# A change to a kernel

A Trainium2 kernel in raw Bass. Each change is traced through the code before it is run; then its result is given, and at the end why.

## The inputs

From the reference program:

~~~python
D_MODEL = 1024
BATCH = 1
SEQ = 256
DEPTH = 2
EPS = 1e-6
ROPE_THETA = 10000.0
NEG_INF = -1e30
D_FF = 2816
N_BRANCH = 3
MIX_WIDTH = 512
MLA_HEADS = 8
MLA_Q_RANK = 256
MLA_KV_RANK = 128
MLA_NOPE = 64
MLA_ROPE = 32
MLA_V = 64
MLA_QK = MLA_NOPE + MLA_ROPE
ATTN_BLOCK_Q = 128
GDN_HEADS = 4
GDN_DK = 128
GDN_DV = 128
GDN_CONV = 4
GDN_CHUNK = 64
MOBA_HEADS = 8
MOBA_DH = 64
MOBA_BLOCK = 256
MOBA_TOPK = 3
MOBA_QCHUNK = 64
IN_SPLITS = (
    MLA_Q_RANK,
    MLA_KV_RANK,
    MLA_ROPE,
    GDN_HEADS * GDN_DK,
    GDN_HEADS * GDN_DK,
    GDN_HEADS * GDN_DV,
    GDN_HEADS,
    GDN_HEADS,
    GDN_HEADS * GDN_DV,
    3 * MOBA_HEADS * MOBA_DH,
    N_BRANCH * D_MODEL,
)
D_IN = sum(IN_SPLITS)
SC_GROUPS = 8
SC_WIDTH = 512
SC_WIDTH_CONV = 3
CF_GROUPS = 8
CF_WIDTH = 512
CF_WIDTH_CONV = 31
EV_IN = 3 * SC_WIDTH + 2 * CF_WIDTH
EV_OUT_IN = SC_WIDTH + CF_WIDTH
LRU_HEADS = 8
LRU_WIDTH = 512
LRU_BLOCK = LRU_WIDTH // LRU_HEADS
LRU_CONV = 4
LRU_C = 8.0
def setup_inputs(seed=0):
    out = dict(first_inputs(seed))
    for name, value in second_inputs(seed + 1).items():
        if name != "x":
            out[name + "_2"] = value
    return out
def setup_inputs(seed=0):
    import zlib
    import numpy as np
    out = dict(_drawn_inputs(seed))
    spreads = {}
    factors = {'ffa_norm': 2.938,
     'mla_cq_norm': 8.0,
     'mla_ckv_norm': 8.0,
     'mla_q_norm': 8.0,
     'mla_k_norm': 8.0,
     'gdn_out_norm': 4.845,
     'moba_q_norm': 8.0,
     'moba_k_norm': 8.0,
     'ffb_norm': 3.761,
     'ev_cf_conv_b_2': 20.542,
     'ev_cf_ln_g_2': 21.388,
     'ev_cf_ln_b_2': 64.0,
     'od_lru_conv_b_2': 200.0,
     'od_lru_ba_2': 200.0,
     'od_lru_bx_2': 200.0,
     'od_q_norm_g_2': 143.672,
     'od_k_norm_g_2': 154.743,
     'ffn_conv_b_2': 64.0,
     'mix_norm_g_2': 2.86,
     'ffn_norm_g_2': 8.0,
     'od_lru_wa_2': 47.504,
     'od_lru_wx_2': 29.104,
     'od_lru_lam_2': 48.304,
     'od_lru_conv_w_2': 8.0}
    for name, (base, spread) in spreads.items():
        noise = np.random.default_rng([zlib.crc32(name.encode()), seed]).standard_normal(out[name].shape)
        drawn = base * np.exp(spread * noise) if base else spread * noise
        out[name] = jnp.asarray(drawn.astype(out[name].dtype))
    for name, factor in factors.items():
        out[name] = (out[name] * factor).astype(out[name].dtype)
    return out
~~~

## The kernel

This version passes the check below. Parts that the changes do not touch are left out, as marked.

~~~python
from contextlib import ExitStack
import numpy as np
import concourse.bass as bass
from concourse import mybir
F32 = mybir.dt.float32
F32R = mybir.dt.float32r
ACT = mybir.ActivationFunctionType
ALU = mybir.AluOpType
AX = mybir.AxisListType
PART = 128
TOK = 256
TT = TOK // PART
DM = 1024
KC = DM // PART
FF = 2816
FT = FF // PART
DEPTH = 2
EPS = 1e-6
NEG = -1e30
UC = 1024
# ... lines 21 to 26 stand in the diff
QR, KVR = 256, 128
GH, GD, GK = 4, 128, 4
CFK, SCK = 31, 3
POOL_TAPS = 9
PE_TAPS = 7
DVE_TAPS = CFK - POOL_TAPS - PE_TAPS
DG, DH, DD = 3, 4, 64
DW = DG * DH * DD
# ... lines 35 to 41 stand in the diff
    def run(name, count):
        nonlocal n
        at[name] = n
        n += count
    for l in range(DEPTH):
        run(("ffa", l), 3 * FT)
# ... lines 48 to 69 left out
def order():
# ... lines 71 to 76 left out
    def ffn(key):
# ... lines 78 to 103 left out
STREAM, POS = order()
# ... lines 105 to 111 left out
HALVED, N_HALVED = columns(
# ... lines 113 to 115 left out
WHOLE, N_WHOLE = columns(
# ... lines 117 to 121 left out
CONST, N_CONST = columns(
    [("ident", 128), ("tri", 128), ("m0", 128), ("m0t", 128), ("mt", (LEVELS - 1) * 128), ("causal", 128),
     ("cosm", TT * 32), ("sinm", TT * 32), ("cosl", TT * 16), ("sinl", TT * 16)])
LATE, N_LATE = columns([("dneg", 9 * 128), ("wa", 512), ("wx", 512)])
# ... lines 126 to 142 left out
    for step, band in ((1, j >= i), (4, (i - j) % 4 == 0), (16, (i - j) % 16 == 0)):
# ... lines 144 to 162 left out
        self.sem, self.steps, self.done = sem, {s: n for n, s in enumerate(steps)}, 0
# ... lines 164 to 187 left out
def build(nc, stream, params, consts, late_in, x_in, out):
    with ExitStack() as ctx:
        def sb(name, shape, dt=F32):
            return ctx.enter_context(nc.sbuf_tensor(name, shape, dt))
        def sem(name):
            return ctx.enter_context(nc.semaphore(name))
# ... lines 194 to 200 left out
        par = sb("par", [PART, N_HALVED + N_WHOLE])
        con = sb("con", [PART, N_CONST])
        ones = sb("ones", [PART, PART])
        nhalf = sb("nhalf", [PART, 64])
        sc = sb("sc", [PART, 512])
# ... lines 206 to 208 left out
        ps = ctx.enter_context(nc.psum_tensor("ps", [PART, 8, 512], F32))
        raw_loaded = [sem(f"raw_loaded{i}") for i in range(RAW)]
        params_loaded, gain_loaded, stored = sem("params_loaded"), sem("gain_loaded"), sem("stored")
# ... lines 212 to 217 stand in the diff
        lo_copied, gu_added = sem("lo_copied"), sem("gu_added")
        x_ready, sq_ready, stat_ready, var_ready = sem("x_ready"), sem("sq_ready"), sem("stat_ready"), sem("var_ready")
        rs_ready, diag_ready, bc_ready = sem("rs_ready"), sem("diag_ready"), sem("bc_ready")
        hn_ready, h_hi_ready, h_ready = sem("hn_ready"), sem("h_hi_ready"), sem("h_ready")
        gate_act, gu_ready, gu_hi_ready, gu_split = sem("gate_act"), sem("gu_ready"), sem("gu_hi_ready"), sem("gu_split")
        conv_in, conv_used = sem("conv_in"), sem("conv_used")
        dve_chain, act_chain, pool_chain = sem("dve_chain"), sem("act_chain"), sem("pool_chain")
        loop_chain = sem("loop_chain")
        cb_ready, conv_ready, silu_th = sem("cb_ready"), sem("conv_ready"), sem("silu_th")
        z_th, zs_ready, m_ready, gate_evac = sem("z_th"), sem("zs_ready"), sem("m_ready"), sem("gate_evac")
        scores_ready, nmax_ready, exp_done, p_ready = sem("scores_ready"), sem("nmax_ready"), sem("exp_done"), sem("p_ready")
        pt_ps, pt_ready, o_ready, o_hi, o_split = sem("pt_ps"), sem("pt_ready"), sem("o_ready"), sem("o_hi"), sem("o_split")
        merge_read, mix_ready, mix_hi, mix_split = sem("merge_read"), sem("mix_ready"), sem("mix_hi"), sem("mix_split")
        pe_ev = [Events(sem("pe_step"), PE_STEPS)]
        dve_ev = [Events(sem("dve_step"), DVE_STEPS)]
        act_ev = [Events(sem("act_step"), ACT_STEPS)]
        pool_ev = [Events(sem("pool_step"), POOL_STEPS)]
        PE, DV, AC, PO = pe_ev[0], dve_ev[0], act_ev[0], pool_ev[0]
# ... lines 236 to 239 left out
        cf_th, sc_copy, pair_read, b_read = sem("cf_th"), sem("sc_copy"), sem("pair_read"), sem("b_read")
        lru_copy, dil_copy = sem("lru_copy"), sem("dil_copy")
# ... lines 242 to 254 left out
        def half(name, i=0, n=1):
            lo, _ = HALVED[name]
            return par[:, lo + i:lo + i + n]
        def whole(name, i=0, n=1):
            lo, _ = WHOLE[name]
# ... lines 260 to 264 left out
        def bank(b, lo=0, hi=512):
            return ps[:, b, lo:hi]
        def flat(ap):
            return ap.rearrange("p a b -> p (a b)")
        def over(ap, n):
            return ap.unsqueeze(2).broadcast_to([PART, ap.shape[1], n])
        def each(ap, n):
            return ap.unsqueeze(1).broadcast_to([PART, n, ap.shape[1]])
        def reg(lo, *dims):
            n = int(np.prod(dims))
            v = arena[:, lo:lo + n]
            return v if len(dims) == 1 else v.rearrange("p (a b) -> p a b", b=dims[-1])
# ... lines 277 to 323 left out
        gflat = gates[:, :, :].rearrange("p a b -> p (a b)")
        late = gflat[:, 0:N_LATE]
# ... lines 326 to 331 stand in the diff
        csb = reg(3400, 4, TOK)
        ysc = reg(4500, 4, TOK)
        o2 = reg(5600, 8, TOK)
# ... lines 335 to 338 left out
        lx = reg(0, 4, TOK + LK - 1)
        lg = reg(1040, 4, TOK)
        xc = reg(2064, 4, TOK)
        qkv = reg(3088, TT, 3 * DW)
# ... lines 343 to 354 left out
        def _(sp):
            g0 = N_HALVED + WHOLE["ffa", 0][0]
            sp.dma_start(par[:, g0:g0 + KC], params[:, g0:g0 + KC]).then_inc(gain_loaded, 16)
            for i in range(2):
# ... lines 359 to 365 stand in the diff
            def load_ffn(n0):
# ... lines 367 to 374 stand in the diff
                        sp.wait_ge(split_ready, 3 * r + u - RAW + 1)
                        sp.dma_start(raw[:, u % RAW, :], stream[bass.ds(3 * r + u + shift, 1)].rearrange("o p n -> (o p) n")
# ... lines 377 to 384 left out
            for c in range(KC):
                sp.wait_ge(x_ready, 8 * (NORMS - 1) + c + 1)
                sp.dma_start(out[:, c, :], x[:, c, :]).then_inc(stored, 16)
            sp.wait_ge(stored, 16 * KC)
            sp.wait_ge(late_loaded, 16)
        @block.scalar
        def _(act):
            chain = [0]
            def link(ins):
                chain[0] += 1
                ins.then_inc(act_chain, 1)
                act.wait_ge(act_chain, chain[0])
            def split(u, j=0):
                if u >= UNITS:
                    return
                act.wait_ge(raw_loaded[u % RAW], 16 * (u // RAW + 1 + 2 * j))
                if u >= SLOTS:
                    act.wait_ge(unit_used, u - SLOTS + 1 + 6 * j)
                nc.scalar.activation(w_hi[:, u % SLOTS, :], raw[:, u % RAW, :], ACT.Copy).then_inc(hi_ready, 1)
            def norm(t):
                for c in range(KC):
                    act.wait_ge(x_ready, 8 * (t - 1) + c + 1)
                    nc.scalar.activation(tmp[:, c, :], x[:, c, :], ACT.Square).then_inc(sq_ready, 1)
                for c in range(KC):
                    act.wait_ge(hn_ready, 8 * before(t) + c + 1)
                    nc.scalar.activation(a_hi[:, c, :], tmp[:, c, :], ACT.Copy).then_inc(h_hi_ready, 1)
            def ffn_norm(t, gain):
                def high(c):
                    nc.scalar.activation(a_hi[:, c, :], x[:, c, :], ACT.Copy, scale=whole(gain, c)).then_inc(h_hi_ready, 1)
                def square(c):
                    nc.scalar.activation(tmp[:, c, :], x[:, c, :], ACT.Square).then_inc(sq_ready, 1)
                if t == 0:
                    act.dma_start(raw[:, 0, :], stream[0]).then_inc(raw_loaded[0], 16)
                    for i in range(2, KC // 2):
                        act.dma_start(x[:, 2 * i:2 * i + 2, :], x_in[:, 2 * i:2 * i + 2, :]).then_inc(x_loaded[i], 16)
                    act.wait_ge(consts_set, 1)
                    nc.scalar.activation(sc[:, 0:1], ones[:, 0:1], ACT.Copy)
# ... lines 422 to 433 stand in the diff
                    act.wait_ge(x_ready, 8 * (t - 1) + c + 1)
                    high(c)
                for c in range(KC):
                    square(c)
            def gating(F, p, j=0):
                act.wait_ge(gs_ready, F + 1 + 2 * j)
                nc.scalar.activation(th2[:, p, :], gus[:, p, 0:TOK], ACT.Tanh, scale=0.5).then_inc(gate_act, 1)
            def low_half(p, u_end, j=0):
                act.wait_ge(unit_used, u_end + 6 * j)
                nc.scalar.activation(glo, ps[:, 4 + 2 * p:6 + 2 * p, TOK:512], ACT.Copy).then_inc(lo_copied, 1)
            def gu_high(F, p, used, j=0):
                act.wait_ge(gu_ready, F + 1 + 2 * j)
                if used:
                    act.wait_ge(unit_used, used + 6 * j)
                nc.scalar.activation(a_hi[:, 8 + p, :], gu2[:, p, :], ACT.Copy).then_inc(gu_hi_ready, 1)
            def ffn(n0, F0, conv=False):
# ... lines 450 to 469 left out
                    return [n0 + 3 * f - 2 + i for i in range(3)]
                if n0 == POS["ffa", 1]:
# ... lines 472 to 477 stand in the diff
                    tile(3, three(3), j)
# ... lines 479 to 481 left out
            def gate_tile(l, i):
                act.wait_ge(unit_used, gate_at(l, i) + 1)
                nc.scalar.activation(gates[:, i, :], bank(6 + i % 2, 0, TOK), ACT.Tanh, scale=0.5).then_inc(gate_evac, 1)
            def exp_scores(g, scale, rs=None):
                p = g % 2
                by = (lambda e, tt: scale) if rs is None else (lambda e, tt: rs[:, 8 * tt + 2 * (g % 4) + e:8 * tt + 2 * (g % 4) + e + 1])
                neg, sums, _, _ = pair_stats(p)
                act.wait_ge(nmax_ready, g + 1)
                for e in range(2):
                    nc.scalar.activation(Pb[p][:, e, 0:128], bank(e, 0, 128), ACT.Exp, bias=neg[:, e:e + 1], scale=by(e, 0),
                                         accum_out=sums[:, e:e + 1])
                    i = nc.scalar.activation(Pb[p][:, e, 128:384], bank(e, 128, 384), ACT.Exp, bias=neg[:, 2 + e:3 + e],
                                             scale=by(e, 1), accum_out=sums[:, 2 + e:3 + e])
# ... lines 495 to 521 left out
            def mixer(l):
# ... lines 523 to 537 left out
                for p in range(6):
# ... lines 539 to 542 left out
                    for q in range(2):
                        c = 2 * p + q
                        i = nc.scalar.activation(y[:, c, :], bank((2 + p) % 6, q * TOK, (q + 1) * TOK), ACT.Copy,
                                                 scale=half(("gconv", l), GK * c + GK - 1))
# ... lines 547 to 549 left out
                    if p == 4:
# ... lines 551 to 555 left out
                        for f in range(3):
                            i = nc.scalar.activation(a_hi[:, 8 + f, :], bank(6 + f // 2, (f % 2) * TOK, (f % 2 + 1) * TOK), ACT.Copy,
                                                     scale=whole(("cgain", l), f))
# ... lines 559 to 668 left out
            def even():
# ... lines 670 to 672 left out
                def products(count):
                    for n in range(tap[0], min(tap[0] + count, 4 * POOL_TAPS)):
                        i, k = 2 * (n // (2 * POOL_TAPS)) + n % 2, CFK - POOL_TAPS + n % (2 * POOL_TAPS) // 2
                        act.wait_ge(pair_read, i + 1)
                        if n >= 8:
                            act.wait_ge(part_sum, n - 7)
                        nc.scalar.activation(tapped[:, n % 8, :], ub[:, i, k:k + TOK], ACT.Copy,
                                             scale=half("cfconv", CFK * i + k)).then_inc(tap_ready, 1)
                    tap[0] += count
                def diagonals(i):
                    for k in range(PE_TAPS):
                        e = nc.scalar.activation(wdiag[:, PE_TAPS * i + k, :], ident, ACT.Copy,
                                                 scale=half("cfconv", CFK * i + DVE_TAPS + k))
# ... lines 686 to 692 stand in the diff
                        diagonals(i)
                for i in range(4):
                    u = n0 + 8 + 2 * i
                    split(u + AHEAD); split(u + 1 + AHEAD)
                    act.wait_ge(unit_used, u + 2)
                    nc.scalar.activation(csb[:, i, :], bank((4, 5, 0, 1)[i], 0, TOK), ACT.Copy).then_inc(sc_copy, 1)
# ... lines 699 to 716 left out
                for p in range(2):
                    act.wait_ge(*DV2.at(0, f"yb{p}"))
                    nc.scalar.activation(flat(lnth[:, 2 * p:2 * p + 2, :]), flat(cf[:, 2 * p:2 * p + 2, :]), ACT.Tanh
                                         ).then_inc(*AC2.sig(0, f"lnth{p}"))
                split(e0 + 2 + AHEAD)
                for p in range(2):
                    act.wait_ge(*DV2.at(0, f"o2_{p}"))
                    nc.scalar.activation(a_hi[:, 12 + 2 * p:14 + 2 * p, :], o2[:, 4 + 2 * p:6 + 2 * p, :], ACT.Copy
# ... lines 725 to 727 left out
            def odd():
                n0 = POS["lru_in"]
# ... lines 730 to 738 stand in the diff
                act.wait_ge(lru_copy, 4)
                nc.scalar.activation(gin, lg, ACT.Square).then_inc(*AC2.sig(0, "lgsq"))
# ... lines 741 to 743 left out
                        split(d0 + i + AHEAD)
                def dil_evac(i):
# ... lines 746 to 752 stand in the diff
                dil_split(0, 1, 2, 3)
                dil_evac(0)
                act.wait_ge(*DV2.at(0, "gin"))
                nc.scalar.activation(gin, gin, ACT.Tanh, scale=0.7978845608028654).then_inc(*AC2.sig(0, "gth"))
# ... lines 757 to 762 left out
                for i in range(4):
                    q = nc.scalar.activation(thr[:, i, :], bank(6 + i // 2, (i % 2) * TOK, (i % 2 + 1) * TOK), ACT.Tanh,
                                             scale=0.5, bias=half("lru_ba", i))
# ... lines 766 to 768 left out
                for i in range(4):
                    q = nc.scalar.activation(thi[:, i, :], bank(4 + i // 2, (i % 2) * TOK, (i % 2 + 1) * TOK), ACT.Tanh,
                                             scale=0.5, bias=half("lru_bx", i))
# ... lines 772 to 789 left out
                def d_exps(h):
# ... lines 791 to 793 left out
                    for g in range(DG):
                        rs = [drs["q"][:, 12 * j + DH * g + h:12 * j + DH * g + h + 1] for j in range(TT)]
                        nc.scalar.activation(Pd[p][:, g, 0:128], bank(3 * p + g, 0, 128), ACT.Exp, bias=s[:, 0:1],
                                             scale=rs[0], accum_out=s[:, 2 + g:3 + g])
                        q = nc.scalar.activation(Pd[p][:, g, 128:384], bank(3 * p + g, 128, 384), ACT.Exp, bias=s[:, 1:2],
                                                 scale=rs[1], accum_out=s[:, 5 + g:6 + g])
# ... lines 800 to 822 left out
            def d_turned(h):
                act.wait_ge(d_ptps, h + 1)
                nc.scalar.activation(PTd[h % 2], ps[:, 3 * (h % 2):3 * (h % 2) + 3, 0:384], ACT.Copy).then_inc(d_pt, 1)
            def d_high(pair):
                act.wait_ge(d_o, pair + 1)
                nc.scalar.activation(a_hi[:, 12 + pair, :], bank(6 + pair, 0, TOK), ACT.Copy).then_inc(d_hi, 1)
            t, F = 0, 0
            for l in range(DEPTH):
                ffn_norm(t, ("ffa", l)); t += 1
                ffn(POS["ffa", l], F); F += FT
                act.wait_ge(params_loaded, 32)
                norm(t); t += 1
                mixer(l)
                ffn_norm(t, ("ffb", l)); t += 1
                ffn(POS["ffb", l], F); F += FT
# ... lines 838 to 844 stand in the diff
        @block.gpsimd
        def _(pool):
# ... lines 847 to 852 left out
            def norm(t):
                pool.wait_ge(var_ready, t + 1)
                rsqrt(sc[:, 4:6], sc[:, 2:4]).then_inc(rs_ready, 1)
# ... lines 856 to 905 left out
        def _(dve):
# ... lines 907 to 914 left out
            def link(ins):
                need(tick(ins))
            V.memset(ones[:], 1.0).then_inc(consts_set, 1)
            def split(u, j=0):
                if u >= UNITS:
                    return
                dve.wait_ge(hi_ready, u + 1 + 6 * j)
                V.tensor_tensor(w_lo[:, u % SLOTS, :], raw[:, u % RAW, :], w_hi[:, u % SLOTS, :], ALU.subtract
                                ).then_inc(split_ready, 1)
            def update(t, units, factor, gain=None):
                for c in range(KC):
                    if c < KC - 2:
                        dve.wait_ge(bank_done, 3 * (t - 1) + c // 2 + 1)
                    else:
                        dve.wait_ge(unit_used, units)
                    V.scalar_tensor_tensor(x[:, c, :], bank(c // 2, (c % 2) * TOK, (c % 2 + 1) * TOK), factor, x[:, c, :],
                                           ALU.mult, ALU.add).then_inc(x_ready, 1)
                if gain:
# ... lines 933 to 940 stand in the diff
            def variance(t, b=6):
                dve.wait_ge(stat_ready, t + 1)
                V.tensor_scalar(sc[:, 2:4], bank(b, 0, 2), 1.0 / DM, EPS, ALU.mult, ALU.add).then_inc(var_ready, 1)
            def scales(t):
                dve.wait_ge(rs_ready, t + 1)
                V.tensor_scalar(diag[:, 0:128], ident, sc[:, 4:5], None, ALU.mult)
                V.tensor_scalar(diag[:, 128:256], ident, sc[:, 5:6], None, ALU.mult).then_inc(diag_ready, 1)
                dve.wait_ge(bc_ready, t + 1)
            def gained_low(t, c, gain):
# ... lines 950 to 953 left out
                else:
                    dve.wait_ge(x_ready, 8 * (t - 1) + c + 1)
                V.scalar_tensor_tensor(a_lo[:, c, :], x[:, c, :], whole(gain, c), a_hi[:, c, :], ALU.mult, ALU.subtract
                                       ).then_inc(h_ready, 1)
            def norm(t, gain):
                variance(t)
                scales(t)
                def low(c):
                    dve.wait_ge(h_hi_ready, 8 * t + c + 1)
                    V.tensor_tensor(a_lo[:, c, :], tmp[:, c, :], a_hi[:, c, :], ALU.subtract).then_inc(h_ready, 1)
                for c in range(KC):
                    V.scalar_tensor_tensor(tmp[:, c, :], x[:, c, :], whole(gain, c), bank(7, 0, TOK), ALU.mult, ALU.mult
                                           ).then_inc(hn_ready, 1)
                    if c >= 2:
# ... lines 968 to 973 stand in the diff
                                each(rrow, 2), ALU.mult).then_inc(gs_ready, 1)
            def added(p, W, j=0):
                dve.wait_ge(lo_copied, W + 2 * j)
                V.tensor_tensor(gus[:, p, :].rearrange("p (a b) -> p a b", b=TOK), ps[:, 4 + 2 * p:6 + 2 * p, 0:TOK], glo, ALU.add
                                ).then_inc(gu_added, 1)
            def scaled(F, p, j=0):
                v = gus[:, p, :].rearrange("p (a b) -> p a b", b=TOK)
                dve.wait_ge(gu_added, wide_tiles(F) + 2 * j)
                V.tensor_tensor(v, v, each(rrow, 2), ALU.mult).then_inc(gs_ready, 1)
# ... lines 983 to 992 left out
            def ffn(n0, F0, t, conv=False):
# ... lines 994 to 1020 left out
                    return [n0 + 3 * f - 2 + i for i in range(3)]
                if n0 == POS["ffa", 1]:
# ... lines 1023 to 1031 stand in the diff
                with dve.Fori(0, (FT - 4) // 2) as j:
                    tile(2, three(2), j)
# ... lines 1034 to 1058 left out
            def score_max(g, scale, rs=None):
                neg, _, mx, _ = pair_stats(g % 2)
# ... lines 1061 to 1072 left out
            def normalise(g):
                p = g % 2
                _, sums, _, rec = pair_stats(p)
# ... lines 1076 to 1150 left out
            def mixer(l):
# ... lines 1152 to 1166 left out
                beta, sp, g = sc[:, 104:112], sc[:, 232:240], sc[:, 240:248]
# ... lines 1168 to 1315 left out
                step = [0]
# ... lines 1317 to 1415 left out
            def even():
# ... lines 1417 to 1419 left out
                link(V.memset(cx[:, :, 0:SCK - 1], 0.0))
                last = [0, 0]
                def taps(lo, hi):
                    for n in range(lo, min(hi, 4 * DVE_TAPS)):
                        pair, k, q = n // (2 * DVE_TAPS), n % (2 * DVE_TAPS) // 2, n % 2
                        i = 2 * pair + q
                        w = half("cfconv", CFK * i + k)
                        if k == 0:
                            dve.wait_ge(pair_read, i + 1)
                            last[q] = tick(V.tensor_scalar(cf[:, i, :], ub[:, i, 0:TOK], w, whole("cfbias", i), ALU.mult, ALU.add))
                        else:
# ... lines 1431 to 1444 stand in the diff
                        split(u + AHEAD)
                        u += 1
# ... lines 1447 to 1454 stand in the diff
                    for k in range(SCK):
                        for i in (2 * q, 2 * q + 1):
                            w = whole("scconv", SCK * i + k)
                            if k == 0:
                                dve.wait_ge(pair_read, 5 + i)
                                n[i] = tick(V.tensor_scalar(ysc[:, i, :], cx[:, i, 0:TOK], w, None, ALU.mult))
                            else:
                                need(n[i])
                                n[i] = tick(V.scalar_tensor_tensor(ysc[:, i, :], cx[:, i, k:k + TOK], w, ysc[:, i, :], ALU.mult, ALU.add))
# ... lines 1464 to 1471 stand in the diff
                                    ALU.subtract).then_inc(*DV2.sig(0, f"ysc_lo{q}"))
                split(b0 + AHEAD)
                taps(step, 4 * DVE_TAPS)
# ... lines 1475 to 1477 left out
                link(V.tensor_tensor(flat(cf), flat(cf), flat(cfp), ALU.add))
                dve.wait_ge(*PE2.at(0, "cfps"))
                for p in range(2):
                    v = flat(cf[:, 2 * p:2 * p + 2, :])
# ... lines 1482 to 1516 left out
                for p in range(2):
                    dve.wait_ge(*AC2.at(0, f"lnth{p}"))
                    V.scalar_tensor_tensor(flat(o2[:, 4 + 2 * p:6 + 2 * p, :]), flat(lnth[:, 2 * p:2 * p + 2, :]), 1.0,
                                           flat(cf[:, 2 * p:2 * p + 2, :]), ALU.add, ALU.mult).then_inc(*DV2.sig(0, f"o2_{p}"))
                for p in range(2):
                    dve.wait_ge(*AC2.at(0, f"o2_hi{p}"))
                    V.tensor_tensor(a_lo[:, 12 + 2 * p:14 + 2 * p, :], o2[:, 4 + 2 * p:6 + 2 * p, :], a_hi[:, 12 + 2 * p:14 + 2 * p, :],
# ... lines 1524 to 1526 left out
            def odd():
                n0 = POS["lru_in"]
# ... lines 1529 to 1539 stand in the diff
                            for i in (2 * q, 2 * q + 1):
                                w = whole("lruconv", LK * i + k)
                                if k == 0:
                                    n[i] = tick(V.tensor_scalar(xc[:, i, :], lx[:, i, 0:TOK], w, whole("lrubias", i), ALU.mult, ALU.add))
                                    continue
                                need(n[i])
                                e = V.scalar_tensor_tensor(xc[:, i, :], lx[:, i, k:k + TOK], w, xc[:, i, :], ALU.mult, ALU.add)
                                if (k, i) == (LK - 1, 3):
# ... lines 1548 to 1556 left out
                sp = sc[:, 296:300]
# ... lines 1558 to 1632 left out
                V.scalar_tensor_tensor(flat(thi), flat(gin), 0.5, flat(tqb), ALU.mult, ALU.mult).then_inc(*DV2.sig(0, "ylru"))
# ... lines 1634 to 1641 left out
                V.tensor_tensor(a_lo[:, 12 + pair, :], bank(6 + pair, 0, TOK), a_hi[:, 12 + pair, :], ALU.subtract).then_inc(d_lo, 1)
            split(0)
# ... lines 1644 to 1651 stand in the diff
            for l in range(DEPTH):
                t += 1
                ffn(POS["ffa", l], F, t - 1); F += FT
                if l == 0:
                    dve.wait_ge(params_loaded, 32)
                    V.tensor_scalar(par[:, 0:N_HALVED], par[:, 0:N_HALVED], 0.5, None, ALU.mult).then_inc(halved, 1)
                    dve.wait_ge(halved, 1)
                update(t, POS["ffa", l] + 3 * FT, 1.0)
                norm(t, ("mix", l)); t += 1
                mixer(l)
# ... lines 1662 to 1675 stand in the diff
                return nc.tensor.matmul(o, a, b, start=start, stop=stop, **k)
            def ffn_stat(t):
                if t == 0:
                    pe.wait_ge(consts_set, 1)
                    pe.wait_ge(consts_loaded, 16)
                for q in range(2):
                    pe.wait_ge(sq_sum, 2 * FFN_NORMS.index(t) + q + 1)
                    for j in range(TT):
                        i = mm(bank(5, j, j + 1), ssum[:, q, 128 * j:128 * j + 128], ones[:, 0:1], start=(q == 0 and j == 0),
                               stop=(q == 1), skip_group_check=True)
                i.then_inc(stat_ready, 1)
            def ffn_spread(t):
                pe.wait_ge(diag_ready, t + 1)
                mm(bank(5, 0, TOK), ones[:], diag[:]).then_inc(bc_ready, 1)
            def norm(t):
                for c in range(KC):
                    pe.wait_ge(sq_ready, 8 * t + c + 1)
                    for j in range(TT):
                        i = mm(bank(6, j, j + 1), tmp[:, c, 128 * j:128 * j + 128], ones[:, 0:1], start=(c == 0 and j == 0),
                               stop=(c == KC - 1), skip_group_check=True)
                i.then_inc(stat_ready, 1)
                pe.wait_ge(diag_ready, t + 1)
                mm(bank(7, 0, TOK), ones[:], diag[:]).then_inc(bc_ready, 1)
            def fm(u, o, j=0, t=None, middle=None):
                s = u % SLOTS
                pe.wait_ge(split_ready, u + 1 + 6 * j)
                for k in range(KC):
                    if t is not None:
                        pe.wait_ge(h_ready, 8 * t + k + 1)
                    if middle and k == KC // 2:
                        middle()
                    w = slice(k * 128, (k + 1) * 128)
                    mm(o, w_hi[:, s, w], a_hi[:, k, :], start=(k == 0), stop=False)
                    mm(o, w_hi[:, s, w], a_lo[:, k, :], start=False, stop=False)
                    i = mm(o, w_lo[:, s, w], a_hi[:, k, :], start=False, stop=(k == KC - 1))
                i.then_inc(unit_used, 1)
# ... lines 1712 to 1719 left out
            def fm_pair(u, b, t):
                s = [(u + q) % SLOTS for q in range(2)]
                o = [bank(b, q * TOK, (q + 1) * TOK) for q in range(2)]
                for k in range(KC):
                    w = slice(k * 128, (k + 1) * 128)
                    pe.wait_ge(h_hi_ready, 8 * t + k + 1)
                    for q in range(2):
                        if k == 0:
                            pe.wait_ge(split_ready, u + q + 1)
                        mm(o[q], w_hi[:, s[q], w], a_hi[:, k, :], start=(k == 0 and q == 0), stop=False, skip_group_check=True)
                        mm(o[q], w_lo[:, s[q], w], a_hi[:, k, :], start=False, stop=False, skip_group_check=True)
                for k in range(KC):
                    w = slice(k * 128, (k + 1) * 128)
                    pe.wait_ge(h_ready, 8 * t + k + 1)
                    for q in range(2):
                        i = mm(o[q], w_hi[:, s[q], w], a_lo[:, k, :], start=False, stop=(k == KC - 1), skip_group_check=True)
                        if k == KC - 1:
                            i.then_inc(unit_used, 1)
# ... lines 1738 to 1749 left out
            def tm(u, b, cols, kts, k0, first, last, t=None, banks=None, c0=0):
                s = u % SLOTS
                pe.wait_ge(split_ready, u + 1)
                step = UC // kts
# ... lines 1754 to 1765 left out
                q.then_inc(unit_used, 1)
            def ffn(n0, F0, t):
                def gate_up(f, u, j=0):
# ... lines 1769 to 1773 left out
                    else:
                        fm(u, bank(4 + 2 * p, 0, TOK))
                        fm(u + 1, bank(4 + 2 * p, TOK, 512))
                def down(f, u, first, last, j=0):
                    pe.wait_ge(gu_split, F0 + f + 1 + 2 * j)
                    km(u, 8 + f % 2, first, last, j)
# ... lines 1780 to 1789 stand in the diff
                    gate_up(3, n0 + 7, j)
                    down(1, n0 + 9, False, False, j)
# ... lines 1792 to 1866 left out
            def mixer(l, t):
# ... lines 1868 to 2057 left out
                    branch_unit(l, 8 + dp)
                for k in range(KC):
# ... lines 2060 to 2072 stand in the diff
                    o = bank(2 + i // 2, (i % 2) * TOK, (i % 2 + 1) * TOK)
                    for k in range(PE_TAPS):
# ... lines 2075 to 2077 left out
                def b_unit(i):
                    fm(n0 + 16 + i, bank(6 + i // 2, (i % 2) * TOK, (i % 2 + 1) * TOK))
                b_unit(0)
                b_unit(1)
                pe.wait_ge(pair_read, 8)
# ... lines 2083 to 2088 left out
                for c in range(4):
                    pe.wait_ge(*AC2.at(0, f"lnsq{c // 2}"))
                    for j in range(TT):
                        e = mm(bank(5, j, j + 1), tmp[:, c, 128 * j:128 * j + 128], ones[:, 0:1], start=(c == 0 and j == 0),
# ... lines 2093 to 2097 left out
                mm(bank(4, 0, TOK), ones[:], diag[:]).then_inc(*PE2.sig(0, "lnbc"))
# ... lines 2099 to 2101 left out
                km(POS["ev_out"] + 3, 11, False, False)
                for k in range(4, 8):
# ... lines 2104 to 2112 stand in the diff
                    for n in range(first, first + count):
                        if i < 4:
# ... lines 2115 to 2120 stand in the diff
                pe.wait_ge(*DV2.at(0, "dgcol"))
                dil_units(1)
                pe.wait_ge(lru_copy, 4)
# ... lines 2124 to 2126 left out
                pe.wait_ge(dil_copy, 2)
                for name, b, step in (("wa", 6, "r"), ("wx", 4, "i")):
# ... lines 2129 to 2131 left out
                    e.then_inc(*PE2.sig(0, step))
# ... lines 2133 to 2183 left out
                pe.wait_ge(dil_copy, 5)
# ... lines 2185 to 2196 left out
            for l in range(DEPTH):
                ffn(POS["ffa", l], F, t); F += FT; t += 1
                norm(t)
# ... lines 2200 to 2206 stand in the diff
    import concourse.bacc as bacc
    from concourse.bass_utils import run_bass_kernel_spmd as run
    a = {k: np.asarray(v) for k, v in inputs.items()}
    stream = np.zeros((UNITS, PART, UC), np.float32)
    def fm(u, w):
        n = w.shape[1] // 128
        stream[u:u + n] = w.reshape(8, 128, n, 128).transpose(2, 1, 0, 3).reshape(n, 128, UC)
# ... lines 2214 to 2218 left out
    def ffn(u, gate, up, down):
# ... lines 2220 to 2257 left out
    params = np.zeros((PART, N_HALVED + N_WHOLE), np.float32)
# ... lines 2259 to 2264 left out
    taps = lambda v: np.swapaxes(feat(v), 1, 2).reshape(128, -1)
# ... lines 2266 to 2288 left out
    con, late = constants()
    for name, k in (("wa", "od_lru_wa_2"), ("wx", "od_lru_wx_2")):
        lo, _ = LATE[name]
# ... lines 2292 to 2302 left out
~~~

## The check

Each version is built for the chip and then run in the instruction-level simulator with its race detector on. The run must end, and the outputs must be finite and agree with the reference within bounds. A version can fail by a data race, a semaphore race, a deadlock, NaN or inf, wrong values, a read of memory that it has not written, or a refusal by the build. The simulator fills memory that was never written with NaN and refuses most reads of bytes that still belong to an earlier tile.

## Change 1, to the kernel above

~~~diff
--- before.py
+++ after.py
@@ -21,6 +21,7 @@
 RAW = 3
 SLOTS = 6
 AHEAD = SLOTS - 1
+WARM = 16
 MH, MD = 8, 64
 LH, LN, LR, LV = 8, 64, 32, 64
 LD = LN + LR
@@ -35,7 +36,8 @@
 LK = 4
 SMALL = QR + KVR + LR + 2 * GH
 LEVELS = 7
-FFN_NORMS = (0, 2, 3, 5, 7, 9)
+FFN_NORMS = (0, 2, 3, 5, 6, 7, 8, 9)
+EVEN_NORM, ODD_NORM = 6, 8
 FFN_UNITS = (("ffa", 0), ("ffb", 0), ("ffa", 1), ("ffb", 1), ("ffn", 0), ("ffn", 1))
 def plan():
     at, n = {}, 0
@@ -212,6 +214,7 @@
         x_loaded = [sem(f"x_loaded{i}") for i in range(KC // 2)]
         bank_done = sem("bank_done")
         consts_set, halved = sem("consts_set"), sem("halved")
+        ev_scaled = sem("ev_scaled")
         hi_ready, split_ready, unit_used = sem("hi_ready"), sem("split_ready"), sem("unit_used")
         consts_loaded = sem("consts_loaded")
         sq_sum, rrow_ready, gs_ready = sem("sq_sum"), sem("rrow_ready"), sem("gs_ready")
@@ -326,6 +329,7 @@
         dneg = late[:, 0:9 * 128].rearrange("p (a b) -> p a b", b=3 * 128)
         gr = lambda lo, *d: (gflat[:, lo:lo + int(np.prod(d))] if len(d) == 1 else
                              gflat[:, lo:lo + int(np.prod(d))].rearrange("p (a b) -> p a b", b=d[-1]))
+        rtok, rtok2 = reg(12400, TOK), reg(12656, TOK)
         ub = reg(0, 4, TOK + CFK - 1)
         cf = reg(1152, 4, TOK)
         cx = reg(2304, 4, TOK + SCK - 1)
@@ -359,7 +363,6 @@
                 sp.dma_start(x[:, 2 * i:2 * i + 2, :], x_in[:, 2 * i:2 * i + 2, :]).then_inc(x_loaded[i], 16)
             sp.dma_start(raw[:, 1, :], stream[1]).then_inc(raw_loaded[1], 16)
             sp.dma_start(raw[:, 2, :], stream[2]).then_inc(raw_loaded[2], 16)
-            sp.dma_start(con[:], consts).then_inc(consts_loaded, 16)
             def load(u):
                 sp.wait_ge(split_ready, u - RAW + 1)
                 sp.dma_start(raw[:, u % RAW, :], stream[STREAM[u]]).then_inc(raw_loaded[u % RAW], 16)
@@ -367,8 +370,7 @@
                 for u in range(max(n0, RAW), n0 + 4):
                     load(u)
                 if n0 == 0:
-                    sp.dma_start(par[:, 0:g0], params[:, 0:g0]).then_inc(params_loaded, 16)
-                    sp.dma_start(par[:, g0 + KC:], params[:, g0 + KC:]).then_inc(params_loaded, 16)
+                    sp.dma_start(con[:], consts).then_inc(consts_loaded, 16)
                 with sp.Fori(0, FT - 2) as r:
                     for i, shift in enumerate((1, 1, -2)):
                         u = n0 + 4 + i
@@ -422,12 +424,14 @@
                     split(0)
                     act.wait_ge(gain_loaded, 16)
                     for c in range(KC):
+                        if c == KC // 2:
+                            split(1)
                         act.wait_ge(x_loaded[c // 2], 16)
                         high(c)
-                    split(1)
+                    split(2)
                     for c in range(KC):
                         square(c)
-                    for u in range(2, AHEAD):
+                    for u in range(3, AHEAD):
                         split(u)
                     return
                 for c in range(KC):
@@ -472,6 +476,10 @@
                     split(n0 - 1 + AHEAD)
                 split(n0 + AHEAD); split(n0 + 1 + AHEAD)
                 tile(0, [])
+                if n0 == 0:
+                    g0 = N_HALVED + WHOLE["ffa", 0][0]
+                    act.dma_start(par[:, 0:g0], params[:, 0:g0]).then_inc(params_loaded, 16)
+                    act.dma_start(par[:, g0 + KC:], params[:, g0 + KC:]).then_inc(params_loaded, 16)
                 tile(1, [n0 + 2, n0 + 3])
                 with act.Fori(0, (FT - 4) // 2) as j:
                     tile(2, three(2), j)
@@ -686,7 +694,7 @@
                     e.then_inc(*AC2.sig(0, f"diag{i}"))
                 for i in range(4):
                     split(n0 + 2 * i + AHEAD); split(n0 + 2 * i + 1 + AHEAD)
-                    act.wait_ge(unit_used, n0 + 2 * i + 2)
+                    act.wait_ge(ev_scaled, i + 1)
                     nc.scalar.activation(lnth[:, i, :], bank(i, TOK, 512), ACT.Tanh, scale=0.5).then_inc(cf_th, 1)
                     products((0, 2, 4, 4)[i])
                     if i < 2:
@@ -730,9 +738,6 @@
                 split(n0 - 1 + AHEAD)
                 for q in range(4):
                     split(n0 + 2 * q + AHEAD); split(n0 + 2 * q + 1 + AHEAD)
-                    act.wait_ge(unit_used, n0 + 2 * q + 2)
-                    o = lx[:, 2 * q:2 * q + 2, LK - 1:] if q < 2 else lg[:, 2 * q - 4:2 * q - 2, :]
-                    nc.scalar.activation(o, bank(q).rearrange("p (a b) -> p a b", b=TOK), ACT.Copy).then_inc(lru_copy, 1)
                 act.wait_ge(*DV2.at(0, "lamz"))
                 link(nc.scalar.activation(sc[:, 288:292], sc[:, 284:288], ACT.Abs))
                 nc.scalar.activation(sc[:, 292:296], sc[:, 288:292], ACT.Exp, scale=-1.0).then_inc(*AC2.sig(0, "spe"))
@@ -746,7 +751,10 @@
                     g, n = DIL_ORDER[i], 4 if i < 4 else 2
                     act.wait_ge(unit_used, d0 + 4 * i + n)
                     b, w = (4, 6, 0, 6, 6)[i], 128 * n
-                    nc.scalar.activation(qkv[:, :, 512 * g:512 * g + w], ps[:, b:b + 2, 0:w], ACT.Copy).then_inc(dil_copy, 1)
+                    act.wait_ge(rs_ready, ODD_NORM + 1)
+                    for j in range(TT):
+                        e = nc.scalar.activation(qkv[:, j, 512 * g:512 * g + w], ps[:, b + j, 0:w], ACT.Copy, scale=sc[:, 4 + j:5 + j])
+                    e.then_inc(dil_copy, 1)
                 def squares(i, copied):
                     act.wait_ge(dil_copy, copied)
                     nc.scalar.activation(dsq[i], dil[i], ACT.Square).then_inc(*AC2.sig(0, i + "sq"))
@@ -838,7 +846,7 @@
             act.wait_ge(x_ready, 8 * (t - 1) + 8)
             act.dma_start(late, late_in).then_inc(late_loaded, 16)
             for i, mix in enumerate((even, odd)):
-                norm(t); t += 1
+                ffn_norm(t, ("mix2", i)); t += 1
                 mix()
                 ffn_norm(t, ("ffn2", i)); t += 1
                 ffn(POS["ffn", i], F, conv=True); F += FT
@@ -933,8 +941,10 @@
                     for c in range(KC):
                         gained_low(t, c, gain)
                     square_sums(t)
-            def square_sums(t):
+            def square_sums(t, between=None):
                 for q in range(2):
+                    if q and between:
+                        split(between)
                     dve.wait_ge(sq_ready, 8 * t + 4 * q + 4)
                     V.tensor_reduce(ssum[:, q, :], tmp[:, 4 * q:4 * q + 4, :].rearrange("p c t -> p t c"), AX.X, ALU.add
                                     ).then_inc(sq_sum, 1)
@@ -968,6 +978,15 @@
                         low(c - 2)
                 low(KC - 2)
                 low(KC - 1)
+            def token_scales(t, n0):
+                split(n0 + AHEAD)
+                variance(t, 5)
+                split(n0 + 1 + AHEAD)
+                scales(t)
+                V.tensor_copy(rtok, bank(5, 0, TOK)).then_inc(rrow_ready, 1)
+                dve.wait_ge(rrow_ready, FFN_NORMS.index(t) + 1)
+            def pairwise(v):
+                return v.rearrange("p (a b) -> p a b", b=TOK)
             def scaled_narrow(p, u_end):
                 dve.wait_ge(unit_used, u_end)
                 V.tensor_tensor(gus[:, p, :].rearrange("p (a b) -> p a b", b=TOK), bank(4 + 2 * p).rearrange("p (a b) -> p a b", b=TOK),
@@ -1023,9 +1042,12 @@
                     split(n0 - 1 + AHEAD)
                 split(n0 + AHEAD)
                 variance(t, 5)
-                split(n0 + 1 + AHEAD)
+                if t:
+                    split(n0 + 1 + AHEAD)
                 scales(t)
                 V.tensor_copy(rrow, bank(5, 0, TOK)).then_inc(rrow_ready, 1)
+                if t == 0:
+                    split(n0 + 1 + AHEAD)
                 dve.wait_ge(rrow_ready, FFN_NORMS.index(t) + 1)
                 tile(0, [])
                 tile(1, [n0 + 2, n0 + 3])
@@ -1431,14 +1453,21 @@
                             need(last[q])
                             last[q] = tick(V.scalar_tensor_tensor(cf[:, i, :], ub[:, i, k:k + TOK], w, cf[:, i, :], ALU.mult, ALU.add))
                 step, EARLY, MEAN = 0, 7, 4
+                token_scales(EVEN_NORM, n0)
+                link(V.tensor_tensor(rtok2, rtok, rtok, ALU.mult))
                 for i in range(4):
-                    split(n0 + 2 * i + AHEAD); split(n0 + 2 * i + 1 + AHEAD)
+                    if i:
+                        split(n0 + 2 * i + AHEAD); split(n0 + 2 * i + 1 + AHEAD)
+                    dve.wait_ge(unit_used, n0 + 2 * i + 2)
+                    V.tensor_tensor(pairwise(bank(i)), pairwise(bank(i)), each(rtok, 2), ALU.mult).then_inc(ev_scaled, 1)
+                    if i >= 2:
+                        taps(step, step + EARLY)
+                        step += EARLY
                     dve.wait_ge(cf_th, i + 1)
                     V.scalar_tensor_tensor(ub[:, i, CFK - 1:], lnth[:, i, :], 1.0, bank(i, 0, TOK), ALU.add, ALU.mult
                                            ).then_inc(pair_read, 1)
-                    if i >= 1:
-                        taps(step, step + EARLY)
-                        step += EARLY
+                taps(step, step + EARLY)
+                step += EARLY
                 for i in range(4):
                     u = n0 + 8 + 2 * i
                     for _ in range(2):
@@ -1447,8 +1476,8 @@
                         taps(step, step + MEAN)
                         step += MEAN
                     dve.wait_ge(sc_copy, i + 1)
-                    V.tensor_tensor(cx[:, i, SCK - 1:], csb[:, i, :], bank((4, 5, 0, 1)[i], TOK, 512), ALU.mult
-                                    ).then_inc(pair_read, 1)
+                    link(V.tensor_tensor(cx[:, i, SCK - 1:], csb[:, i, :], bank((4, 5, 0, 1)[i], TOK, 512), ALU.mult))
+                    V.tensor_tensor(cx[:, i, SCK - 1:], cx[:, i, SCK - 1:], rtok2, ALU.mult).then_inc(pair_read, 1)
                 n = [0] * 4
                 b0, e0 = n0 + 16, POS["ev_out"]
                 def short_taps(q):
@@ -1464,8 +1493,8 @@
                 def short_out(q):
                     dve.wait_ge(unit_used, b0 + 2 + 2 * q)
                     need(n[2 * q + 1])
-                    V.tensor_tensor(flat(o2[:, 2 * q:2 * q + 2, :]), flat(ysc[:, 2 * q:2 * q + 2, :]), bank(6 + q), ALU.mult
-                                    ).then_inc(b_read, 1)
+                    link(V.tensor_tensor(flat(o2[:, 2 * q:2 * q + 2, :]), flat(ysc[:, 2 * q:2 * q + 2, :]), bank(6 + q), ALU.mult))
+                    V.tensor_tensor(o2[:, 2 * q:2 * q + 2, :], o2[:, 2 * q:2 * q + 2, :], each(rtok, 2), ALU.mult).then_inc(b_read, 1)
                 def short_low(q):
                     dve.wait_ge(*AC2.at(0, f"ysc_hi{q}"))
                     V.tensor_tensor(a_lo[:, 8 + 2 * q:10 + 2 * q, :], o2[:, 2 * q:2 * q + 2, :], a_hi[:, 8 + 2 * q:10 + 2 * q, :],
@@ -1529,11 +1558,16 @@
                 split(n0 - 1 + AHEAD)
                 link(V.memset(lx[:, :, 0:LK - 1], 0.0))
                 V.tensor_scalar(sc[:, 284:288], whole("lam", 0, 4), -1.0, None, ALU.mult).then_inc(*DV2.sig(0, "lamz"))
+                token_scales(ODD_NORM, n0)
                 V.tensor_tensor(diag[:, 0:DD], whole("dilq", 0, DD), whole("dilk", 0, DD), ALU.mult)
                 V.tensor_tensor(diag[:, DD:2 * DD], whole("dilq", 0, DD), whole("dilk", 0, DD), ALU.mult).then_inc(*DV2.sig(0, "dg"))
                 n = [0] * 4
                 for q in range(4):
-                    split(n0 + 2 * q + AHEAD); split(n0 + 2 * q + 1 + AHEAD)
+                    if q:
+                        split(n0 + 2 * q + AHEAD); split(n0 + 2 * q + 1 + AHEAD)
+                    dve.wait_ge(unit_used, n0 + 2 * q + 2)
+                    o = lx[:, 2 * q:2 * q + 2, LK - 1:] if q < 2 else lg[:, 2 * q - 4:2 * q - 2, :]
+                    V.tensor_tensor(o, pairwise(bank(q)), each(rtok, 2), ALU.mult).then_inc(lru_copy, 1)
                     if q < 2:
                         dve.wait_ge(lru_copy, q + 1)
                         for k in range(LK):
@@ -1644,8 +1678,9 @@
             for c in range(KC):
                 gained_low(0, c, ("ffa", 0))
             split(1)
-            square_sums(0)
-            for u in range(2, AHEAD):
+            split(2)
+            square_sums(0, 3)
+            for u in range(4, AHEAD):
                 split(u)
             dve.wait_ge(consts_loaded, 16)
             t, F = 0, 0
@@ -1662,14 +1697,14 @@
                 update(t, POS["out", l] + 8, 0.5, ("ffb", l))
                 t += 1
                 ffn(POS["ffb", l], F, t - 1); F += FT
-                update(t, POS["ffb", l] + 3 * FT, 1.0, None if l else ("ffa", l + 1))
+                update(t, POS["ffb", l] + 3 * FT, 1.0, ("mix2", 0) if l else ("ffa", l + 1))
             for i, (mix, end) in enumerate(((even, POS["ev_out"] + 8), (odd, POS["od_out"] + 6))):
-                norm(t, ("mix2", i)); t += 1
+                t += 1
                 mix()
                 update(t, end, 1.0, ("ffn2", i))
                 t += 1
                 ffn(POS["ffn", i], F, t - 1, conv=True); F += FT
-                update(t, POS["ffn", i] + 3 * FT, 1.0)
+                update(t, POS["ffn", i] + 3 * FT, 1.0, None if i else ("mix2", 1))
         @block.tensor
         def _(pe):
             def mm(o, a, b, start=True, stop=True, **k):
@@ -1780,10 +1815,18 @@
                 if t:
                     fm_pair(n0, 4, t)
                 else:
+                    pe.wait_ge(consts_set, 1)
+                    for _ in range(WARM):
+                        mm(bank(7, 0, 128), ones[:], ones[:])
                     fm(n0, bank(4, 0, TOK), 0, t)
                     fm(n0 + 1, bank(4, TOK, 512))
-                fm(n0 + 2, bank(6, 0, TOK), middle=lambda: ffn_stat(t))
-                fm(n0 + 3, bank(6, TOK, 512), middle=lambda: ffn_spread(t))
+                    fm(n0 + 2, bank(6, 0, TOK))
+                    ffn_stat(t)
+                    fm(n0 + 3, bank(6, TOK, 512))
+                    ffn_spread(t)
+                if t:
+                    fm(n0 + 2, bank(6, 0, TOK), middle=lambda: ffn_stat(t))
+                    fm(n0 + 3, bank(6, TOK, 512), middle=lambda: ffn_spread(t))
                 gate_up(2, n0 + 4)
                 down(0, n0 + 6, True, False)
                 with pe.Fori(0, (FT - 4) // 2) as j:
@@ -2060,13 +2103,18 @@
                     pe.wait_ge(mix_split, 4 * l + k // 2 + 1)
                     km(POS["out", l] + k, k, k == 0, k == KC - 1)
             def even(t):
+                head = {3: lambda: ffn_stat(t), 4: lambda: ffn_spread(t)}
                 n0 = POS["ev_in"]
-                for i in range(8):
+                pe.wait_ge(x_ready, 8 * (t - 1) + 2)
+                fm_pair(n0, 0, t)
+                for i in range(1, 8):
                     b = (0, 1, 2, 3, 4, 5, 0, 1)[i]
+                    if i == 5:
+                        pe.wait_ge(rrow_ready, FFN_NORMS.index(t) + 1)
                     if i >= 6:
                         pe.wait_ge(pair_read, i - 5)
                     for q in range(2):
-                        fm(n0 + 2 * i + q, bank(b, q * TOK, (q + 1) * TOK), 0, t if i == 0 and q == 0 else None)
+                        fm(n0 + 2 * i + q, bank(b, q * TOK, (q + 1) * TOK), middle=head.get(2 * i + q))
                 for i in range(4):
                     pe.wait_ge(*AC2.at(0, f"diag{i}"))
                     pe.wait_ge(pair_read, 4)
@@ -2104,9 +2152,12 @@
                     pe.wait_ge(*DV2.at(0, f"o2_lo{(k - 4) // 2}"))
                     km(POS["ev_out"] + k, 8 + k, False, k == 7)
             def odd(t):
+                head = {3: lambda: ffn_stat(t), 4: lambda: ffn_spread(t)}
                 n0 = POS["lru_in"]
-                for i in range(8):
-                    fm(n0 + i, bank(i // 2, (i % 2) * TOK, (i % 2 + 1) * TOK), 0, t if i == 0 else None)
+                pe.wait_ge(x_ready, 8 * (t - 1) + 2)
+                fm_pair(n0, 0, t)
+                for i in range(2, 8):
+                    fm(n0 + i, bank(i // 2, (i % 2) * TOK, (i % 2 + 1) * TOK), middle=head.get(i))
                 d0 = POS["dil_in"]
                 def dil_units(i, first=0, count=4):
                     b = (4, 6, 0, 6, 6)[i]
@@ -2115,6 +2166,7 @@
                             tm(d0 + 4 * i + n, b, 512, 2, 2 * n, n == 0, n == 3)
                         else:
                             tm(d0 + 16 + n, b, 256, 4, 4 * n, n == 0, n == 1)
+                pe.wait_ge(rrow_ready, FFN_NORMS.index(t) + 1)
                 pe.wait_ge(*DV2.at(0, "dg"))
                 nc.tensor.transpose(bank(6, 0, 128), diag[:, 0:128], ident).then_inc(*PE2.sig(0, "dgT"))
                 dil_units(0)
@@ -2200,7 +2252,6 @@
                 mixer(l, t); t += 1
                 ffn(POS["ffb", l], F, t); F += FT; t += 1
             for i, mix in enumerate((even, odd)):
-                norm(t)
                 mix(t); t += 1
                 ffn(POS["ffn", i], F, t); F += FT; t += 1
 def kernel(**inputs):
~~~

### Trace

1. Hunks in order.
   - `WARM = 16`; `FFN_NORMS` gains 6 and 8; new `EVEN_NORM, ODD_NORM`; new semaphore `ev_scaled`; `rtok, rtok2` at arena columns 12400 to 12911.
   - SP: `con` now loads after `load(3)`; the two `par` loads leave SP for the ACT queue after `tile(0, [])`.
   - ACT, t=0: `split(1)` and `split(2)` move earlier. `even` waits `ev_scaled`. `odd` loses its four copies into `lx`/`lg`. `dil_evac` scales by `sc[:, 4+j]`. `norm` becomes `ffn_norm`.
   - DVE: `square_sums(between)`, `token_scales`, `pairwise`; a later `split(6)` at t=0; in-place scaling of banks 0 to 3; `rtok2` and `rtok` products; `lx`/`lg` evacuation; gains in the updates.
   - PE: warm matmuls on bank 7; a t=0 order; `fm_pair` heads in `even`/`odd`; stat and spread on bank 5 inside units 3 and 4; `norm(t)` removed.

2. Startup: does moving `con` close a cycle? `load(3)` waits `split_ready` 1, supplied by DVE `split(0)`, which needs only raw slot 0 and ACT's split. `con` follows at once. Its printed early users wait: DVE `consts_loaded` 16 before ffn, PE in `ffn_stat(0)`. DVE `split(4)` precedes that wait; raw 4 is loaded in trip r=0 after `split_ready` 2. No link goes back to `con`, so no cycle.

3. Startup order of splits. ACT: 0, highs 0-3, 1, highs 4-7, 2, squares, 3, 4. DVE: 0, eight lows, 1, 2, first reduce (`sq_ready` 4), `split(3)`, second reduce (`sq_ready` 8), 4. Both number the units 0,1,2,3,4, so `hi_ready` u+1 means unit u. `split(3)` waits for ACT past its squares, and those need nothing further from DVE. It closes.

4. PE at t=0: warm matmuls read `ones` after `consts_set` 1 and write bank 7. Tiles 0 and 1 use banks 4 and 6, stat and spread use bank 5. Spread needs `diag_ready` 1, reached by DVE without `split(6)`, which now follows the `rrow` copy. `gate_up(2, 4)` needs units 4 and 5. ACT does 6 after `unit_used` 1. No cycle.

5. Params: `params_loaded` still totals 32 from two DMAs. ACT and DVE wait for 32 after the first ffn, and the `ffa` gain has its own load. The destination pieces exclude `g0:g0+KC`, so nothing overlaps that gain.

6. Counters. Norm numbers are 0 ffa, 1 mix, 2 ffb, 3, 4, 5, 6 even, 7 ffn2, 8 odd, 9 ffn2. DVE: after ffb of l=1 t=6, and `update(6, .., ("mix2", 0))` produces h for 6. Then `t += 1` gives 7, update 7 carries ffn2, t=8, update 8 carries mix2 1, and finally t=10 has no gain. `sq_ready`, `h_hi_ready` and `h_ready` advance 8 per norm; stat, var, rs, diag and bc advance one. `rrow_ready` index for 6 is 4, so 5; 7 gives 6; 8 gives 7; 9 gives 8. `token_scales` supplies the fifth and seventh. `sq_sum` uses the same index. Consistent.

7. Head of `even`: `fm_pair(n0, 0, t)` overwrites bank 0 after `x_ready` 42, meaning updates c=0,1 have read it. Can bank 1 be overwritten early? The pair waits `h_ready` 56; that low part follows all eight updates on x, hence all reads of banks 0-3. Closed. In `odd` the numbers are 58 and 72, by the same argument.

8. Bank 5 in `even`: stat in unit 3, spread in unit 4 after `diag_ready` 7, so after variance read the bank. Unit 10 writes bank 5 after `rrow_ready` 5, so after the `rtok` copy. Starts clear bits per bank, as the Trainium skill's PSUM page states, and units 3 and 4 accumulate in banks 1 and 2, so a start in bank 5 leaves them intact.

9. Does DVE starve PE before spread? `split(n0+5)` and `split(n0+6)` need `unit_used` n0 and n0+1 on ACT; the pair gives these. Unit 4 needs `split_ready` n0+5, that is `split(n0+4)`; the start of DVE's `even` is left out, though `odd` prints that split.

10. Scaling loop. i=0: DVE waits `unit_used` n0+2, multiplies bank 0, raises `ev_scaled` 1; ACT reads it, raises `cf_th` 1; DVE reads bank 0 after that. DVE thus sees its own PSUM write complete through ACT, so no stale read-after-write, and the bank is never touched by both. i=1: ACT raises `cf_th` 2 before products n=0,1 wait `pair_read` 1, 2. i=2: DVE taps 0-6 need `pair_read` 2; satisfied. i=3: taps 7-13; afterwards 14-20. The total is 21 as before. Unit 12 reuses bank 0 after `pair_read` 1. One PSUM operand per multiply, fp32 output: legal.

11. Arithmetic: gate tanh and value get rstd in place; the c·x product gets `rtok2`, linked before use; b gets `rtok`. `link` separates each in-place second product, and `pair_read` and `b_read` fire on the second. Values match a norm applied first.

12. `odd`: DVE evacuates banks 0-3 as `lru_copy` 1 to 4 and itself waits q+1 before the taps. ACT's Square of `lg` waits 4; PE waits 4 before reusing bank 0. ACT's removed waits do not gate the splits. `diag` is rewritten with `dg` after `bc_ready` 9, so after PE read it. The transpose on bank 6 and `dil_units(0)` on banks 4,5 follow `rrow_ready` 7.

13. `dil_evac`: rows are tokens, so `sc[:, 4+j]` is the per-partition rstd; `rs_ready` 9 orders the Pool write. `dil_copy` fires on the second copy; ScalarE is strict FIFO per the Trainium skill, and one increment per i keeps the thresholds. Pool's next `rsqrt` into 4:6 comes with norm 9.

14. Open: arena size and several arena tenants are left out, so columns 12400-12911 cannot be proved free. Printed tenants end at 7696.

15. Forecast: no printed line yields a fault. The riskiest access is the in-place scaling of bank i shared with ACT, closed by `act.wait_ge(ev_scaled, i + 1)` and `cf_th`. Residual risk is the unseen arena tenants of `rtok`. A pass is expected.

Verdict before the run: it passes the check (chance of passing: 80 in 100).

### Result

The version passed the check. It also gave the right result on a Trainium2 chip.

## Why change 1 passed

A near version failed with a data race:

~~~text
PsumBankConflict: PSUM bank conflict (core 0): PE WRITE(ps) and the earlier DVE READ(ps) both use PSUM bank 0, partitions 0-31, and nothing orders them: the earlier instruction is DVE instruction #1954 and engine PE is only synchronized with DVE instructions through #1953.
[cut]
~~~

From that version to this one:

~~~diff
--- before.py
+++ after.py
@@ -2106,4 +2106,5 @@
                 head = {3: lambda: ffn_stat(t), 4: lambda: ffn_spread(t)}
                 n0 = POS["ev_in"]
+                pe.wait_ge(x_ready, 8 * (t - 1) + 2)
                 fm_pair(n0, 0, t)
                 for i in range(1, 8):
@@ -2154,4 +2155,5 @@
                 head = {3: lambda: ffn_stat(t), 4: lambda: ffn_spread(t)}
                 n0 = POS["lru_in"]
+                pe.wait_ge(x_ready, 8 * (t - 1) + 2)
                 fm_pair(n0, 0, t)
                 for i in range(2, 8):
~~~

The easiest place to break is the new head of `even` and `odd`. `fm_pair(n0, 0, t)` writes bank 0, and the preceding `update` reads bank 0 twice, for c=0 and c=1. Inside the pair the first wait is only `pe.wait_ge(h_hi_ready, 8 * t + k + 1)`. In `odd`, ACT's `high(0)` supplies that after `x_ready` `8 * (t - 1) + c + 1` with c=0, so it proves the c=0 update only.

The added `pe.wait_ge(x_ready, 8 * (t - 1) + 2)`, 42 for t=6 and 58 for t=8, also covers c=1. The near version lacks exactly these two lines. Its message has PE writing bank 0 against DVE read #1954, with PE synchronized through #1953. Likely those are the c=1 and c=0 updates; the message does not say which mixer.

Banks 1 to 3 need no such line: their units follow the pair's `h_ready` waits, and `gained_low` runs after all eight updates.

The deciding rule, from the message and the PSUM page, is that two engines' accesses to one bank and quadrant must be ordered, whatever the columns. The page says an overlap raises `PSUM_COLLISION` on trn2; no chip run of the near version is shown.

The trace in hindsight. Step 7 decided it: it gave 42 and 58 as the `x_ready` values covering c=0 and c=1, and `h_ready` 56 and 72 for the other banks; all four recount correctly. It did not say that in `odd` `h_hi_ready` alone covers only c=0.

Step 9 is false in "the pair gives these". `split(n0+5)` waits `unit_used` n0, which the last unit before the pair supplies; the pair gives only n0+1.

Step 9 also rested on the left-out start of DVE's `even`, and step 14 on left-out arena tenants. The pass settles both for this run: no deadlock, and no corruption from the arena columns of `rtok`.

To carry over. When a matmul that starts on the first high part replaces one that waited for the whole norm, check that its wait covers every earlier read of its PSUM bank, since one bank here holds two chunks and the first chunk's signal, as in `odd`, can prove only one.
